# A change to a kernel

A Trainium2 kernel in Tile. Each change is traced through the code before it is run; then its result is given, and at the end why.

## The inputs

From the reference program:

~~~python
D_MODEL = 1024
BATCH = 1
SEQ = 512
DEPTH = 1
CTX_LEN = 256
GRID_W = 64
CONV_W = 1024
CONV_K = 31
LRU_W = 1024
LRU_HEADS = 16
LRU_HD = LRU_W // LRU_HEADS
LRU_CONV_K = 4
LRU_PAD = ((LRU_CONV_K - 1) // 2, LRU_CONV_K // 2)
LRU_C = 8.0
FFN_W = 2560
FFN_K = 3
N_MOD = 6
EPS = 1e-6
IN_W = 2 * CONV_W + 2 * LRU_W + 2 * D_MODEL
SPLIT_IN = (2 * CONV_W, 2 * CONV_W + LRU_W, 2 * CONV_W + 2 * LRU_W)
kernel_name = 'hybrid_conformer_rglru_prefix_dit'
_drawn_inputs = setup_inputs
def setup_inputs(seed: int = 0) -> dict:
    key = jax.random.key(seed)
    ks = jax.random.split(key, 32)
    def nrm(k, shape, scale):
        return jax.random.normal(k, shape, jnp.float32) * scale
    def gain(k, shape):
        return 1.0 + 0.05 * jax.random.normal(k, shape, jnp.float32)
    u = jax.random.uniform(ks[21], (DEPTH, 2, LRU_W), jnp.float32, minval=0.9, maxval=0.999)
    a = u ** (1.0 / LRU_C)
    lam = jnp.log(a) - jnp.log1p(-a)
    return {
        'x': nrm(ks[0], (BATCH, SEQ, D_MODEL), 1.0),
        'c': nrm(ks[1], (BATCH, D_MODEL), 1.0),
        'ctx': nrm(ks[2], (BATCH, CTX_LEN, D_MODEL), 1.0),
        'c_ctx': nrm(ks[3], (D_MODEL,), 1.0),
        'w_ada': nrm(ks[4], (DEPTH, D_MODEL, N_MOD * D_MODEL), 0.5 * D_MODEL ** -0.5),
        'b_ada': nrm(ks[5], (DEPTH, N_MOD * D_MODEL), 0.02),
        'g_pre_mix': gain(ks[6], (DEPTH, D_MODEL)),
        'g_post_mix': gain(ks[7], (DEPTH, D_MODEL)),
        'g_pre_ffn': gain(ks[8], (DEPTH, D_MODEL)),
        'g_post_ffn': gain(ks[9], (DEPTH, D_MODEL)),
        'w_in': nrm(ks[10], (DEPTH, D_MODEL, IN_W), D_MODEL ** -0.5),
        'dw_conv': nrm(ks[11], (DEPTH, CONV_K, CONV_W), CONV_K ** -0.5),
        'ln_conv_g': gain(ks[12], (DEPTH, CONV_W)),
        'ln_conv_b': nrm(ks[13], (DEPTH, CONV_W), 0.02),
        'w_proj_conv': nrm(ks[14], (DEPTH, CONV_W, D_MODEL), CONV_W ** -0.5),
        'lru_conv_w': nrm(ks[15], (DEPTH, LRU_CONV_K, LRU_W), LRU_CONV_K ** -0.5),
        'lru_conv_b': nrm(ks[16], (DEPTH, LRU_W), 0.02),
        'w_rgate': nrm(ks[17], (DEPTH, 2, LRU_HEADS, LRU_HD, LRU_HD), LRU_HD ** -0.5),
        'b_rgate': nrm(ks[18], (DEPTH, 2, LRU_W), 0.02),
        'w_igate': nrm(ks[19], (DEPTH, 2, LRU_HEADS, LRU_HD, LRU_HD), LRU_HD ** -0.5),
        'b_igate': nrm(ks[20], (DEPTH, 2, LRU_W), 0.02),
        'lru_lambda': lam,
        'w_proj_lru': nrm(ks[22], (DEPTH, LRU_W, D_MODEL), LRU_W ** -0.5),
        'w_out': nrm(ks[23], (DEPTH, D_MODEL, D_MODEL), D_MODEL ** -0.5),
        'w_up': nrm(ks[24], (DEPTH, D_MODEL, 2 * FFN_W), D_MODEL ** -0.5),
        'dw_ffn': nrm(ks[25], (DEPTH, FFN_K, FFN_K, 2 * FFN_W), 1.0 / FFN_K),
        'w_down': nrm(ks[26], (DEPTH, FFN_W, D_MODEL), FFN_W ** -0.5),
    }
def setup_inputs(seed=0):
    import zlib
    import numpy as np
    out = dict(_drawn_inputs(seed))
    spreads = {}
    factors = {'g_pre_mix': 3.248,
     'g_post_mix': 3.648,
     'g_pre_ffn': 2.975,
     'g_post_ffn': 3.782,
     'ln_conv_g': 24.687,
     'ln_conv_b': 59.267,
     'lru_conv_b': 2.753,
     'b_rgate': 26.615,
     'b_igate': 23.385}
    for name, (base, spread) in spreads.items():
        noise = np.random.default_rng([zlib.crc32(name.encode()), seed]).standard_normal(out[name].shape)
        drawn = base * np.exp(spread * noise) if base else spread * noise
        out[name] = __import__('jax').numpy.asarray(drawn.astype(out[name].dtype))
    for name, factor in factors.items():
        out[name] = (out[name] * factor).astype(out[name].dtype)
    return out
~~~

## The kernel

This version passes the check below. Parts that the changes do not touch are left out, as marked.

~~~python
from contextlib import ExitStack
import concourse.bass as bass
import concourse.tile as tile
from concourse import mybir
from concourse._compat import with_exitstack
from concourse.masks import make_identity
F32 = mybir.dt.float32
F32R = mybir.dt.float32r
AF = mybir.ActivationFunctionType
ALU = mybir.AluOpType
PSUM = bass.MemoryType.PSUM
D = 1024
NB = 8
T = 512
TC = 256
TA = T + TC
FW = 20
GW = 64
GH = T // GW
EPS = 1e-6
_COLS = [("b_ada", 48), ("g_pre_mix", 8), ("g_post_mix", 8), ("g_pre_ffn", 8), ("g_post_ffn", 8),
         ("ln_g", 8), ("ln_b", 8), ("lru_b", 8), ("b_r", 16), ("b_i", 16), ("lam", 16), ("c", 8), ("c_ctx", 8),
         ("lru_w", 32), ("dw31", 248), ("dw9", 360)]
_OFF = {}
# ... lines 25 to 28 left out
NP = _n
@with_exitstack
def backbone_kernel(es: ExitStack, tc: tile.TileContext, x, ctxt, par, wadq, wada, win, wgate, wpc, wpl, wout,
                    wup, wdn, out):
    nc = tc.nc
    V, S, G, PE = nc.vector, nc.scalar, nc.gpsimd, nc.tensor
    es.enter_context(tc.manual_schedule())
    const = es.enter_context(tc.tile_pool(name="const", bufs=1))
    ring = es.enter_context(tc.tile_pool(name="ring", bufs=1))
    tmp = es.enter_context(tc.tile_pool(name="tmp", bufs=4))
    st = es.enter_context(tc.tile_pool(name="st", bufs=4))
    pa = es.enter_context(tc.tile_pool(name="pa", bufs=1))
    pd = es.enter_context(tc.tile_pool(name="pd", bufs=1))
    es_g = ExitStack()
    pg = es_g.enter_context(tc.tile_pool(name="pg", bufs=1))
    ps_cv = es.enter_context(tc.tile_pool(name="ps_cv", bufs=2, space=PSUM))
    ps_mm = es.enter_context(tc.tile_pool(name="ps_mm", bufs=2, space=PSUM))
    P = const.tile([128, NP], F32, name="P")
    nc.sync.dma_start(out=P, in_=par)
    def col(name, i=0, n=None):
        o, w = _OFF[name]
        return P[:, o + i:o + (w if n is None else i + n)]
    idn = const.tile([128, 128], F32, name="idn")
    make_identity(nc, idn)
    ones = const.tile([128, 128], F32, name="ones")
    G.memset(ones, 1.0)
    mones = const.tile([128, 128], F32, name="mones")
    G.memset(mones, 1.0 / D)
    def flat(t):
        return t.rearrange("p a b -> p (a b)") if len(t.shape) == 3 else t
    def mm2(name):
        return ps_mm.tile([128, 1024], F32, tag="mm2", name=name)
    def mm1(name):
        return ps_mm.tile([128, 512], F32, tag="mm1", name=name)
    turn = [0]
    def mm_any(name):
        turn[0] += 1
        return mm1(name) if turn[0] % 2 else mm2(name)[:, 0:512]
    def cv_tile(name):
        return ps_cv.tile([128, 512], F32, tag="cv", name=name)
    def t_tile(name):
        return tmp.tile([128, 512], F32, tag="t", name=name)
    seq, index, raws, ready, pos = [], {}, {}, {}, {"dma": 0, "cvt": 0}
    def queue(key, src, shape, dst=None, raw=False):
        index[key] = len(seq)
        seq.append((src, shape, dst, raw))
    def dma_to(i):
        while pos["dma"] < min(len(seq), i + 1):
            n = pos["dma"]
            src, shape, _, _ = seq[n]
            if n < 5:
                raws[n] = pq.tile([128] + shape, F32, tag="wa", bufs=10, name="raw")
            else:
                raws[n] = ring.tile([128] + shape, F32, tag="raw", bufs=3, name="raw")
            nc.sync.dma_start(out=raws[n], in_=src)
            pos["dma"] += 1
    def cvt_to(i):
        while pos["cvt"] < min(len(seq), i + 1):
            n = pos["cvt"]
            dma_to(n)
            _, shape, dst, raw = seq[n]
            if raw:
                ready[n] = raws.pop(n)
            else:
                if dst is None:
                    hl = (ring.tile([128] + shape, F32R, tag="whi", bufs=4, name="whi"),
                          ring.tile([128] + shape, F32R, tag="wlo", bufs=4, name="wlo"))
                else:
                    hl = dst()
                t = raws.pop(n)
                S.activation(out=flat(hl[0]), in_=flat(t), func=AF.Copy)
                G.tensor_sub(flat(hl[1]), flat(t), flat(hl[0]))
                ready[n] = hl
            pos["cvt"] += 1
    def W(key, look=2, ahead=2):
        i = index[key]
        cvt_to(i + look)
        dma_to(i + look + ahead)
        return ready[i]
    def mm3(o, lh, ll, rh, rl, first, last):
        PE.matmul(o, lh, rh, start=first, stop=False)
        PE.matmul(o, lh, rl, start=False, stop=False)
        PE.matmul(o, ll, rh, start=False, stop=last)
    def split(src, hi, lo, eng=None):
        S.activation(out=hi, in_=src, func=AF.Copy)
        (eng or V).tensor_sub(lo, src, hi)
    def block(ps, w, rh, rl, ks=range(NB)):
        hi, lo = w
        for k in ks:
            mm3(ps, hi[:, k, :], lo[:, k, :], rh[:, k, :], rl[:, k, :], k == 0, k == NB - 1)
    def rstd_of(ss, name):
        sd = st.tile([128, 1], F32, tag="sd", name="sd" + name)
        S.activation(out=sd, in_=ss, func=AF.Sqrt, scale=1.0 / D, bias=EPS)
        r = st.tile([128, 1], F32, tag="rs", name="rs" + name)
        V.reciprocal(r, sd)
        return r
    es_r = ExitStack()
    ph = es_r.enter_context(tc.tile_pool(name="ph", bufs=1, side="right", reuse_waits="tile"))
    es_q = ExitStack()
    pq = es_q.enter_context(tc.tile_pool(name="pq", bufs=1, side="right", reuse_waits="tile"))
    xs = pg.tile([128, 4, D], F32, tag="g", name="xs")
    xnT = pd.tile([128, NB, T], F32, tag="d", name="xnT")
    Ahi = pa.tile([128, NB, T], F32R, name="Ahi")
    Alo = pa.tile([128, NB, T], F32R, name="Alo")
    chi = ph.tile([128, NB, TC], F32R, name="chi")
    clo = ph.tile([128, NB, TC], F32R, name="clo")
    xcT = pq.tile([128, NB, TC], F32, name="xcT")
    w0h = ph.tile([128, NB, 128], F32R, name="w0h")
    w0l = ph.tile([128, NB, 128], F32R, name="w0l")
    wb = [NB, 128]
    queue(("xr", 0), win[16], wb, lambda: (w0h, w0l))
    queue(("g", 0), win[8], wb)
    queue(("v", 0), win[0], wb)
    queue(("g", 1), win[9], wb)
    queue(("v", 1), win[1], wb)
    for b in range(1, NB):
        queue(("xr", b), win[16 + b], wb)
        queue(("gate", b - 1), wgate[b - 1], [4, 128])
        if b + 1 < NB:
            queue(("g", b + 1), win[9 + b], wb)
            queue(("v", b + 1), win[1 + b], wb)
    for b in range(NB):
        queue(("gt", b), win[24 + b], wb)
        if b == 1:
            queue(("gate", 7), wgate[7], [4, 128])
    for b in range(NB):
        queue(("gb", b), win[40 + b], wb)
        queue(("yb", b), wpl[b], wb)
    for b in range(NB):
        queue(("ga", b), win[32 + b], wb)
    for b in range(NB):
        queue(("ya", b), wpc[b], wb)
        queue(("wa", 3, b), wada[1, :, b, :], [D], raw=True)
        if 1 < b:
            queue(("wo", b - 2), wout[128 * b - 256:128 * b - 128, :], [D], lambda b=b: wo_dst(b - 2))
    for k in (6, 7):
        queue(("wo", k), wout[128 * k:128 * k + 128, :], [D], lambda k=k: wo_dst(k))
    for i in range(FW):
        for s in range(2):
            queue(("up", i, s), wup[i + FW * (1 - s)], wb, (lambda s=s: up_dst(s)) if i == 2 else None)
        if i == 3 or i >= 4 and i % 2 == 0:
            j = 0 if i == 3 else (i - 2) // 2
            queue(("dn", j), wdn[0, j], [2, 512])
    queue(("dn", 9), wdn[0, 9], [2, 512])
    def norm_a(src_rows, slot, junk):
        nc.sync.dma_start(out=slot, in_=src_rows)
        ss = st.tile([128, 1], F32, tag="ss", name="ss")
        S.activation(out=junk, in_=slot, func=AF.Square, accum_out=ss)
        r = rstd_of(ss, "x")
        V.tensor_scalar(out=slot, in0=slot, scalar1=r, scalar2=None, op0=ALU.mult)
    def norm_b(slot, dst):
        for h in range(2):
            ps = cv_tile("tp_ps")
            for k in range(4):
                PE.transpose(ps[:, 128 * k:128 * k + 128], slot[:, 512 * h + 128 * k:512 * h + 128 * k + 128], idn)
            V.tensor_copy(dst[:, 4 * h:4 * h + 4, :], ps.rearrange("p (k t) -> p k t", k=4))
    sT = const.tile([128, NB, 32], F32, name="sT")
    G.memset(sT, 0.0)
    for v, nm in ((0, "c"), (1, "c_ctx")):
        S.activation(out=sT[:, :, v:v + 1], in_=col(nm).unsqueeze(2), func=AF.Silu)
    xrp = []
    for i in range(2):
        t = ph.tile([128, 773], F32, name=f"xrp{i}")
        G.memset(t, 0.0)
        xrp.append(t)
    for t in range(5):
        if t < 4:
            norm_a(x[128 * t:128 * t + 128, :], xs[:, t, :], flat(Alo[:, 2 * t:2 * t + 2, :]))
        if t:
            norm_b(xs[:, t - 1, :], xnT[:, :, 128 * t - 128:128 * t])
    adl = const.tile([128, 48], F32, name="adl")
    adc = const.tile([128, 16], F32, name="adc")
    gsl = const.tile([128, 8], F32, name="gsl")
    gsc = const.tile([128, 8], F32, name="gsc")
    wq = {}
    def ada_load(q):
        for k2 in range(4):
            wq[q, k2] = pq.tile([128, 2, 512], F32, tag="wa", bufs=10, name="wa")
            nc.sync.dma_start(out=wq[q, k2], in_=wadq[q, :, 2 * k2:2 * k2 + 2, :])
    adp = {}
    def ada_mm(q):
        adp[q] = big = cv_tile("ada_ps")
        acc = big[:, 0:128]
        for k2 in range(4):
            w = wq[q, k2]
            for k in range(2):
                for j in range(4):
                    PE.matmul(acc[32 * j:32 * j + 32, :], sT[:, 2 * k2 + k, :], w[:, k, 128 * j:128 * j + 128],
                              start=k2 == 0 and k == 0, stop=k2 == 3 and k == 1)
        adp[q] = big, t_tile("R")
        V.tensor_copy(adp[q][1][:, 0:128], acc)
    def ada_h(q):
        big, R = adp[q]
        tp = big[:, 128:256]
        PE.transpose(tp, R[:, 0:128], idn)
        tv = tp.rearrange("p (m j v) -> p m j v", m=2, j=2)
        for v, dst, gs in ((0, adl, gsl), (1, adc, gsc)):
            V.tensor_add(dst[:, 0:16].rearrange("p (m b) -> p m b", m=2)[:, :, 2 * q:2 * q + 2], tv[:, :, :, v],
                         col("b_ada", 0, 16).rearrange("p (m b) -> p m b", m=2)[:, :, 2 * q:2 * q + 2])
            V.scalar_tensor_tensor(out=gs[:, 2 * q:2 * q + 2], in0=dst[:, 8 + 2 * q:10 + 2 * q], scalar=1.0,
                                   in1=col("g_pre_mix", 2 * q, 2), op0=ALU.add, op1=ALU.mult)
            if v == 0:
                hs = []
                for k in (2 * q, 2 * q + 1):
                    h = t_tile("h")
                    V.tensor_scalar(out=h, in0=xnT[:, k, :], scalar1=gsl[:, k:k + 1], scalar2=adl[:, k:k + 1],
                                    op0=ALU.mult, op1=ALU.add)
                    hs.append(h)
                for k, h in zip((2 * q, 2 * q + 1), hs):
                    split(h, Ahi[:, k, :], Alo[:, k, :])
    def ada_step(k, w, acc):
        s = sT[:, k, 0:1]
        if k == 0:
            V.tensor_scalar(out=acc, in0=w, scalar1=s, scalar2=None, op0=ALU.mult)
        else:
            V.scalar_tensor_tensor(out=acc, in0=w, scalar=s, in1=acc, op0=ALU.mult, op1=ALU.add)
    def ada_cols(m, acc, big=None):
        big = cv_tile("ada_cp") if big is None else big
        for j in range(4):
            PE.matmul(big[32 * j:32 * j + 32, 0:256], ones[:, 0:32], acc[:, 256 * j:256 * j + 256], start=True, stop=True)
        R = t_tile("R2")
        V.tensor_copy(R[:, 0:256], big[:, 0:256])
        tp = big[:, 256:512]
        for q in range(2):
            PE.transpose(tp[:, 128 * q:128 * q + 128], R[:, 128 * q:128 * q + 128], idn)
        V.tensor_add(adl[:, 8 * m:8 * m + 8].rearrange("p (j q) -> p j q", q=2),
                     tp.rearrange("p (q j v) -> p j q v", q=2, j=4)[:, :, :, 0],
                     col("b_ada", 8 * m, 8).rearrange("p (j q) -> p j q", q=2))
    def ada_rows(m, gain, dst, big=None):
        cl = adl[:, 8 * m:8 * m + 8]
        V.tensor_mul(cl, cl, col(gain))
        for n in range(2):
            dg = t_tile("dg")
            for j in range(4):
                V.tensor_scalar(out=dg[:, 128 * j:128 * j + 128], in0=idn, scalar1=cl[:, 4 * n + j:4 * n + j + 1],
                                scalar2=None, op0=ALU.mult)
            ps = cv_tile("row_ps") if big is None else big
            PE.matmul(ps, ones, dg, start=True, stop=True)
            S.activation(out=dst[:, 512 * n:512 * n + 512], in_=ps, func=AF.Copy)
    glu = pg.tile([128, NB, T + 30], F32, tag="g", name="glu")
    G.memset(glu[:, :, 0:15], 0.0)
    G.memset(glu[:, :, T + 15:T + 30], 0.0)
    n_glu = [0]
    def gate_act(ps):
        t = t_tile("tg")
        S.activation(out=t, in_=ps, func=AF.Tanh, scale=0.5)
        return t
    def gate_mul(t, ps, dst):
        V.scalar_tensor_tensor(out=dst, in0=t, scalar=1.0, in1=ps, op0=ALU.add, op1=ALU.mult)
    def glu_mul(t, ps, b):
        gate_mul(t, ps, glu[:, b, 15:15 + T])
        n_glu[0] = b + 1
# ... lines 281 to 284 left out
    def firsts(bl, qs):
        for q in qs:
            for n in bl:
                key, ps = first[n]
                block(ps, ready[index[key]], Ahi, Alo, (2 * q, 2 * q + 1))
# ... lines 290 to 310 left out
    xc_tok = [pq.tile([128, D], F32, tag="wa", bufs=10, name="xc_tok") for _ in range(2)]
# ... lines 312 to 318 left out
    for k in range(0, NB, 2):
        h = t_tile("h").rearrange("p (a t) -> p a t", a=2)
        for a in range(2):
            V.tensor_scalar(out=h[:, a, :], in0=xcT[:, k + a, :], scalar1=gsc[:, k + a:k + a + 1],
                            scalar2=adc[:, k + a:k + a + 1], op0=ALU.mult, op1=ALU.add)
        split(h, chi[:, k:k + 2, :], clo[:, k:k + 2, :])
    wa = [pq.tile([128, D], F32, tag="wa", bufs=10, name="wa2") for _ in range(NB)]
    for k in range(NB):
        nc.sync.dma_start(out=wa[k], in_=wada[0, :, k, :])
    firsts((1, 2, 0, 3, 4), (3,))
    cvt_to(6)
    shalf = const.tile([128, 16], F32, name="shalf")
    nshalf = const.tile([128, 16], F32, name="nshalf")
    y = const.tile([128, 16], F32, name="y")
    lam, e, w, z2 = col("lam"), P[:, _OFF["c"][0]:_OFF["c"][0] + 16], nshalf, shalf
    S.activation(out=e, in_=lam, func=AF.Abs)
    S.activation(out=e, in_=e, func=AF.Exp, scale=-1.0)
    G.tensor_scalar(out=w, in0=e, scalar1=2.0, scalar2=None, op0=ALU.add)
    V.reciprocal(w, w)
    G.tensor_mul(w, w, e)
    G.tensor_mul(z2, w, w)
    terms = [1.0 / (2 * i + 1) for i in range(9)]
    G.tensor_scalar(out=y, in0=z2, scalar1=terms[8], scalar2=terms[7], op0=ALU.mult, op1=ALU.add)
    for i in range(6, -1, -1):
        G.tensor_mul(y, y, z2)
        G.tensor_scalar(out=y, in0=y, scalar1=terms[i], scalar2=None, op0=ALU.add)
    G.tensor_mul(y, y, w)
    G.tensor_scalar(out=e, in0=lam, scalar1=-0.5, scalar2=0.0, op0=ALU.mult, op1=ALU.max)
    G.tensor_add(y, y, e)
    G.tensor_scalar(out=shalf, in0=y, scalar1=8.0, scalar2=None, op0=ALU.mult)
    G.tensor_scalar(out=nshalf, in0=y, scalar1=-8.0, scalar2=None, op0=ALU.mult)
    hb = P[:, _OFF["b_r"][0]:_OFF["b_r"][0] + 32]
    V.tensor_scalar(out=hb, in0=hb, scalar1=0.5, scalar2=None, op0=ALU.mult)
    V.tensor_scalar(out=col("dw31"), in0=col("dw31"), scalar1=0.5, scalar2=None, op0=ALU.mult)
    tb, tcc = gate_act(psB[0]), gate_act(psC[:, 512:1024])
    block(psA[:, T:TA], ready[0], chi, clo)
    for k in range(3):
        ada_step(k, wa[k], wa[0])
    glu_mul(tb, psB[1], 0)
    glu_mul(tcc, psC[:, 0:512], 1)
    ps1 = mm2("xr_ps")
    block(ps1[:, 0:T], W(("xr", 1), 1, 2), Ahi, Alo)
    for k in range(3, NB):
        ada_step(k, wa[k], wa[0])
    ada_cols(2, wa[0])
    es_q.close()
    pl = es_r.enter_context(tc.tile_pool(name="pl", bufs=2, side="right", reuse_waits="tile"))
    lacc = [None]
    def conv31():
        for b0 in range(0, NB, 2):
            while n_glu[0] < b0 + 2:
                yield False
            cv = {}
            for b in (b0, b0 + 1):
                cv[b] = cv_tile("cv31")
                V.tensor_scalar(out=cv[b], in0=glu[:, b, 15:15 + T], scalar1=col("dw31", 31 * b + 15, 1), scalar2=None,
                                op0=ALU.mult)
                yield True
            for k in [i for i in range(1, 31) if i != 15] + [0]:
                for b in (b0, b0 + 1):
                    V.scalar_tensor_tensor(out=cv[b] if k else glu[:, b, 0:T], in0=glu[:, b, k:k + T],
                                           scalar=col("dw31", 31 * b + k, 1), in1=cv[b], op0=ALU.mult, op1=ALU.add)
                    yield True
            if b0 == 2:
                lacc[0] = st.tile([128, T], F32, tag="lnacc", bufs=1, name="lnsum")
                G.tensor_add(lacc[0], glu[:, 0, 0:T], glu[:, 1, 0:T])
            elif b0:
                ln_add(b0 - 2)
        ln_add(NB - 2)
    def ln_add(b0):
        for b in (b0, b0 + 1):
            G.tensor_add(lacc[0], lacc[0], glu[:, b, 0:T])
    rec = pd.tile([128, NB, T], F32, tag="d", name="rec")
    filler = conv31()
    def fill(n):
        for _ in range(n):
            if not next(filler, False):
                return
    xcs, lru = {}, {}
    def xr_post(b, ps):
        pad = xrp[b % 2]
        S.activation(out=pad[:, 1:1 + T], in_=ps[:, 0:T], func=AF.Copy)
        S.activation(out=pad[:, 515:515 + TC], in_=ps[:, T:TA], func=AF.Copy)
        lw = [col("lru_w", 4 * b + k, 1) for k in range(4)]
        xw = pl.tile([128, 770], F32, tag="xw", bufs=1, name="xw")
        S.activation(out=xw, in_=pad[:, 0:770], func=AF.Identity, scale=lw[0], bias=col("lru_b", b, 1))
        for k in (1, 2):
            V.scalar_tensor_tensor(out=xw, in0=pad[:, k:k + 770], scalar=lw[k], in1=xw, op0=ALU.mult, op1=ALU.add)
            fill(1)
        xc = pl.tile([128, TA], F32, tag="xc", name="xc")
        V.scalar_tensor_tensor(out=xc[:, 0:T], in0=pad[:, 3:3 + T], scalar=lw[3], in1=xw[:, 0:T],
                               op0=ALU.mult, op1=ALU.add)
        V.scalar_tensor_tensor(out=xc[:, T:TA], in0=pad[:, 517:517 + TC], scalar=lw[3], in1=xw[:, 514:770],
                               op0=ALU.mult, op1=ALU.add)
        xcs[b] = xc
    def xc_split(b):
        xh = pl.tile([128, TA], F32R, tag="xh", bufs=1, name="xh")
        xl = pl.tile([128, TA], F32R, tag="xl", bufs=1, name="xl")
        split(xcs[b], xh, xl, G)
        xcs[b] = (xcs[b], xh, xl)
    def gates(b, d):
        _, xh, xl = xcs[b]
        gh, gl = ready[index["gate", b]]
        for q in range(2):
            ps = mm2("gate_ps")
            for a0, a1 in ((0, T), (T, TA)):
                mm3(ps[:, a0:a1], gh[:, 2 * d + q, :], gl[:, 2 * d + q, :], xh[:, a0:a1], xl[:, a0:a1], True, True)
            lru[b, d, q] = ps
    def gates_act(b, d):
        i = 8 * d + b
        for q in range(2):
            t = pl.tile([128, TA], F32, tag=f"tg{q}", name=f"tg{q}")
            S.activation(out=t, in_=lru[b, d, q][:, 0:TA], func=AF.Tanh, scale=0.5, bias=hb[:, 16 * q + i:16 * q + i + 1])
            lru[b, d, q] = t
        tr, ti = lru[b, d, 0], lru[b, d, 1]
        a = pl.tile([128, TA], F32, tag="a", name="a")
        S.activation(out=a, in_=tr, func=AF.Exp, scale=nshalf[:, i:i + 1], bias=nshalf[:, i:i + 1])
        S.activation(out=tr, in_=tr, func=AF.Tanh, scale=shalf[:, i:i + 1], bias=shalf[:, i:i + 1])
        e2 = pl.tile([128, TA], F32, tag="e2", name="e2")
        G.tensor_mul(e2, a, a)
        lru[b, d] = (a, e2)
    def gates_dve(b, d):
        tr, ti = lru[b, d, 0], lru[b, d, 1]
        a, e2 = lru[b, d]
        V.scalar_tensor_tensor(out=ti, in0=ti, scalar=1.0, in1=xcs[b][0], op0=ALU.add, op1=ALU.mult)
        fill(1)
        V.scalar_tensor_tensor(out=e2, in0=e2, scalar=1.0, in1=tr, op0=ALU.add, op1=ALU.mult)
    def scans_act(b):
        for d in range(2):
            e2 = lru[b, d][1]
            S.activation(out=e2, in_=e2, func=AF.Sqrt, scale=0.25)
    def scans(b):
        u = []
        for d in range(2):
            (V, G)[d].tensor_mul(lru[b, d, 1], lru[b, d, 1], lru[b, d][1])
            u.append(lru[b, d, 1])
        av = [lru[b, d][0] for d in range(2)]
        hf, hb = lru[b, 0, 0], lru[b, 1, 0]
        V.tensor_tensor_scan(hf[:, T:TA], av[0][:, T:TA], u[0][:, T:TA], 0.0, ALU.mult, ALU.add)
        V.tensor_tensor_scan(rec[:, b, :], av[0][:, 0:T], u[0][:, 0:T], hf[:, TA - 1:TA], ALU.mult, ALU.add)
        V.tensor_tensor_scan(hb[:, TA - 1::-1], av[1][:, TA - 1::-1], u[1][:, TA - 1::-1], 0.0, ALU.mult, ALU.add)
        G.tensor_add(rec[:, b, :], rec[:, b, :], hb[:, 0:T])
    gts = {}
    def gt_block(b):
        gts[b] = mm2("gt_ps")[:, 0:512] if b in (4, 5) else mm1("gt_ps")
        block(gts[b], W(("gt", b)), Ahi, Alo)
    def gt_act(b):
        t = t_tile("ge")
        S.activation(out=t, in_=gts[b], func=AF.Gelu_apprx_tanh)
        gts[b] = t
    def gt_post(b):
        t = gts[b]
        V.tensor_mul(t, t, rec[:, b, :])
        split(t, rgh[:, b, :], rgl[:, b, :], G)
# ... lines 473 to 475 left out
    for b in range(1, NB):
        w = W(("xr", b))
        if b == 1:
            ps = ps1
        else:
            ps = mm2("xr_ps")
            block(ps[:, 0:T], w, Ahi, Alo)
        if b >= 2:
            scans_act(b - 2)
        block(ps[:, T:TA], w, chi, clo)
        if pend is not None:
            glu_mul(*pend)
            pend = None
        if b >= 2:
            scans(b - 2)
        fill(4)
        W(("gate", b - 1))
        if b == 1:
            psg = mm1("g_ps")
            block(psg, W(("g", 2)), Ahi, Alo)
        gates(b - 1, 0)
        xr_post(b, ps)
        gates_act(b - 1, 0)
        if b == 1:
            tg = gate_act(psg)
        elif b + 1 < NB:
            psg = mm1("g_ps")
            block(psg, W(("g", b + 1)), Ahi, Alo)
            tg = gate_act(psg)
        else:
            gt_block(0)
        gates(b - 1, 1)
        gates_dve(b - 1, 0)
        gates_act(b - 1, 1)
        xc_split(b)
        fill(2)
        if b + 1 < NB:
            psv = mm1("v_ps")
            block(psv, W(("v", b + 1)), Ahi, Alo)
            pend = (tg, psv, b + 1)
        else:
            gt_block(1)
        gates_dve(b - 1, 1)
        fill(4)
    W(("gate", 7), 2)
    scans_act(NB - 2)
    gt_act(0)
    gt_act(1)
    gates(7, 0)
    scans(NB - 2)
    gt_block(2)
    gates_act(7, 0)
    fill(2)
    gates(7, 1)
    gt_block(3)
# ... lines 531 to 541 left out
    pw1 = es_o.enter_context(tc.tile_pool(name="pw1", bufs=1, side="right", reuse_waits="tile"))
    es_s = ExitStack()
    prs = es_s.enter_context(tc.tile_pool(name="prs", bufs=1, side="right", reuse_waits="tile"))
    psa = es_s.enter_context(tc.tile_pool(name="psa", bufs=1, side="right", reuse_waits="tile"))
    rgh = prs.tile([128, NB, T], F32R, tag="h", name="rgh")
    rgl = prs.tile([128, NB, T], F32R, tag="l", name="rgl")
    for b in range(4):
        gt_post(b)
    for b in (6, 7):
        gt_block(b)
        gt_act(b - 2)
        gt_post(b - 2)
        fill(5)
    gt_act(6)
    gt_post(6)
    yb = None
    for b in range(NB):
        psg, ps = mm_any("gb_ps"), mm_any("yb_ps")
        block(psg, W(("gb", b)), Ahi, Alo)
        if b == 0:
            gt_act(NB - 1)
            gt_post(NB - 1)
            yb = pd.tile([128, NB, T], F32, tag="d", name="yb")
        fill(7)
        t = gate_act(psg)
        block(ps, W(("yb", b)), rgh, rgl)
        gate_mul(t, ps, yb[:, b, :])
        fill(7)
    gs2 = const.tile([128, 8], F32, name="gs2")
    ggb = pw1.tile([128, D], F32, name="ggb")
    ggb2 = const.tile([128, D], F32, name="ggb2")
    sa = psa.tile([128, NB, T], F32, name="sa")
    sq2 = [None, None]
    def ga_block(b):
        ps = mm_any("ga_ps")
        block(ps, W(("ga", b)), Ahi, Alo)
        S.activation(out=sa[:, b, :], in_=ps, func=AF.Tanh, scale=0.5)
    was = {}
    def ada_dma(k):
        n = k if k < 6 else k - 5
        was[k] = pw1.tile([128, D], F32, tag=f"wo{n // 2}{'hl'[n % 2]}", name="wa")
        nc.sync.dma_start(out=was[k], in_=wada[2, :, k, :])
    for b in range(3):
        ga_block(b)
        fill(7)
    fill(1000)
    cvt_to(index["ga", 5])
    for k in range(6):
        ada_dma(k)
    mean = cv_tile("mean")
    PE.matmul(mean, mones, lacc[0], start=True, stop=True)
    for b in range(NB):
        u = glu[:, b, 0:T]
        V.tensor_sub(u, u, mean)
        if b == 0:
            t = st.tile([128, T], F32, tag="lnacc", bufs=1, name="lnsq")
        else:
            t = ggb[:, 0:T] if b == 1 else t_tile("sq")
        S.activation(out=t, in_=u, func=AF.Square)
        if b < 2:
            sq2[b] = t
        elif b % 2:
            G.tensor_add(sq2[1], sq2[1], t)
        else:
            V.tensor_add(sq2[0], sq2[0], t)
    ga_block(3)
    ga_block(4)
    var = cv_tile("var")
    for i in range(2):
        PE.matmul(var, mones, sq2[i], start=i == 0, stop=i == 1)
    rl = st.tile([128, T], F32, tag="lnacc", bufs=1, name="lnrstd")
    S.activation(out=rl, in_=var, func=AF.Sqrt, bias=EPS)
    V.reciprocal(rl, rl)
    slh = prs.tile([128, NB, T], F32R, tag="h", name="slh")
    sll = prs.tile([128, NB, T], F32R, tag="l", name="sll")
    ga_block(5)
    for b in range(NB):
        u = glu[:, b, 0:T]
        V.tensor_mul(u, u, rl)
        S.activation(out=u, in_=u, func=AF.Silu, scale=col("ln_g", b, 1), bias=col("ln_b", b, 1))
        if b:
            u = glu[:, b - 1, 0:T]
            split(u, slh[:, b - 1, :], sll[:, b - 1, :])
        if b == 3:
            ga_block(6)
    u = glu[:, NB - 1, 0:T]
    split(u, slh[:, NB - 1, :], sll[:, NB - 1, :])
    ga_block(7)
    for k in range(NB):
        ada_step(k, was[k], was[0])
        if 0 < k < 3:
            ada_dma(k + 5)
    wog = pg.tile([128, 4, D], F32R, tag="g", name="wog")
    def wo_dst(k):
        if k < 3:
            return (pw1.tile([128, D], F32R, tag=f"wo{k}h", name=f"wo{k}h"),
                    pw1.tile([128, D], F32R, tag=f"wo{k}l", name=f"wo{k}l"))
        if k < 5:
            return wog[:, 2 * k - 6, :], wog[:, 2 * k - 5, :]
        if k < 6:
            return (ring.tile([128, D], F32R, tag="whi", bufs=4, name="whi"),
                    ring.tile([128, D], F32R, tag="wlo", bufs=4, name="wlo"))
        return pw2.tile([128, D], F32R, name=f"wo{k}h"), pw2.tile([128, D], F32R, name=f"wo{k}l")
    def up_dst(s):
        return (wog[:, 2 * s, :].rearrange("p (a b) -> p a b", a=NB),
                wog[:, 2 * s + 1, :].rearrange("p (a b) -> p a b", a=NB))
    def ya_post(b, ps):
        t = t_tile("mm")
        V.scalar_tensor_tensor(out=t, in0=sa[:, b, :], scalar=1.0, in1=ps, op0=ALU.add, op1=ALU.mult)
        V.tensor_add(t, t, yb[:, b, :])
        split(t, Ahi[:, b, :], Alo[:, b, :])
    for b in range(NB):
        ps = mm_any("ya_ps")
        block(ps, W(("ya", b), 4 if b < 6 else 5 if b < 7 else 1, 1), slh, sll)
        if b == 0:
            ada_cols(4, was[0])
        ya_post(b, ps)
        ada_step(b, ready.pop(index["wa", 3, b]), ggb)
    V.scalar_tensor_tensor(out=gs2, in0=adl[:, 32:40], scalar=1.0, in1=col("g_pre_ffn"), op0=ALU.add, op1=ALU.mult)
    es_s.close()
    es_2 = ExitStack()
    pw2 = es_2.enter_context(tc.tile_pool(name="pw2", bufs=1, side="right", reuse_waits="tile"))
    px = es_2.enter_context(tc.tile_pool(name="px", bufs=2, side="right", reuse_waits="tile"))
    cvt_to(index["wo", 7])
    ada_cols(3, ggb)
    ada_rows(2, "g_post_mix", ggb)
    x2 = pd.tile([128, 4, D], F32, tag="d", name="x2")
    nc.sync.dma_start(out=x2, in_=x.rearrange("(t p) d -> p t d", p=128))
    xns = {}
    def proj(t):
        sl = slice(128 * t, 128 * t + 128)
        ps = mm2("y_ps")
        for k in range(NB):
            wh, wl = ready[index["wo", k]]
            for n in range(2):
                ns = slice(512 * n, 512 * n + 512)
                mm3(ps[:, ns], Ahi[:, k, sl], Alo[:, k, sl], wh[:, ns], wl[:, ns], k == 0, k == NB - 1)
        return ps
    def norm2(t, ps):
        jk = px.tile([128, D], F32, tag="jk", bufs=1, name="jk")
        xw = px.tile([128, D], F32, tag="xw", name="xw2")
        ss = st.tile([128, 1], F32, tag="ss", name="ssy")
        S.activation(out=jk, in_=ps, func=AF.Square, scale=0.5, accum_out=ss)
        V.scalar_tensor_tensor(out=xw, in0=ps, scalar=0.5, in1=ggb, op0=ALU.mult, op1=ALU.mult)
        r = rstd_of(ss, "y")
        V.scalar_tensor_tensor(out=x2[:, t, :], in0=xw, scalar=r, in1=x2[:, t, :], op0=ALU.mult, op1=ALU.add)
        ss = st.tile([128, 1], F32, tag="ss", name="ssx2")
        S.activation(out=jk, in_=x2[:, t, :], func=AF.Square, accum_out=ss)
        r = rstd_of(ss, "h")
        V.tensor_scalar(out=xw, in0=x2[:, t, :], scalar1=r, scalar2=None, op0=ALU.mult)
        xns[t] = xw
    def h2(t):
        sl = slice(128 * t, 128 * t + 128)
        for h in range(2):
            hf = px.tile([128, 4, 128], F32, tag="hf", name="hf")
            tp = cv_tile("h2_ps")
            for k in range(4):
                PE.transpose(tp[:, 128 * k:128 * k + 128], xns[t][:, 512 * h + 128 * k:512 * h + 128 * k + 128], idn)
# ... lines 700 to 713 left out
        ps = proj(t)
# ... lines 715 to 723 left out
        ps = None if i == 0 else mm2("up_ps")
# ... lines 725 to 731 left out
    pz = es.enter_context(tc.tile_pool(name="pz", bufs=1, side="right", reuse_waits="tile"))
    zall = pz.tile([128, 4, GH + 2, GW + 2], F32, tag="z", name="zall")
    G.memset(zall, 0.0)
    zp = [zall[:, i] for i in range(4)]
    def down(i, w, dst, tbs, first, last):
        hi, lo = w
        for t in tbs:
            sl = slice(128 * t, 128 * t + 128)
            mm3(dst[t], ach[:, i, sl], acl[:, i, sl], hi[:, i % 2, :], lo[:, i % 2, :], first, last)
    def down1(i):
        down(i, W(("dn", i // 2)), dn, range(4), i == 0, i == FW - 1)
    zz, cc, fo = {}, {}, {}
    def up_post(i, s, ps):
        z = zp[(2 * i + s) % 4]
        S.activation(out=z[:, 1:1 + GH, 1:1 + GW], in_=ps.rearrange("p (r c) -> p r c", c=GW), func=AF.Copy)
        c = pz.tile([128, GH, GW], F32, tag="cc", bufs=2, name="cc")
        S.activation(out=c, in_=ps.rearrange("p (r c) -> p r c", c=GW), func=AF.Copy,
                     scale=col("dw9", 9 * (i + FW * (1 - s)) + 4, 1))
        zz[i, s], cc[i, s] = z, c
    def act_silu(i):
        S.activation(out=fo[i, 0], in_=fo[i, 0], func=AF.Silu)
    def act_mul(i):
        V.tensor_mul(fo[i, 0], fo[i, 0], fo[i, 1])
        S.activation(out=ach[:, i, :], in_=fo[i, 0], func=AF.Copy)
    def act_lo(i):
        V.tensor_sub(acl[:, i, :], fo[i, 0], ach[:, i, :])
    def conv9(i, hooks):
        cv = [cv_tile("cv9").rearrange("p (r c) -> p r c", c=GW) for _ in range(2)]
# ... lines 760 to 777 left out
    pact = es.enter_context(tc.tile_pool(name="pact", bufs=1, side="right", reuse_waits="tile"))
    ach = pact.tile([128, FW, T], F32R, name="ach")
    acl = pact.tile([128, FW, T], F32R, name="acl")
# ... lines 781 to 804 left out
    w2 = pz.tile([128, 4, 512], F32R, tag="z", name="w2")
    def w2_dst(j):
        if 2 <= j <= 5:
            o = 2 * (j - 2)
            return Ahi[:, o:o + 2, :], Alo[:, o:o + 2, :]
        return w2[:, 0:2, :], w2[:, 2:4, :]
    for j in range(10):
        queue(("d2", j), wdn[1, j], [2, 512], (lambda j=j: w2_dst(j)) if 2 <= j <= 6 else None)
        if j < NB:
            queue(("wa", 5, j), wada[3, :, j, :], [D], raw=True)
    for j in range(2):
        queue(("d2", j + 10), wdn[1, j], [2, 512])
    d2 = [mm1("d2a") for _ in range(2)] + [cv_tile("d2b") for _ in range(2)]
    def final(t):
        ss = st.tile([128, 2], F32, tag="ss2", name="ssf")
        for n, ps in enumerate((dn[t], d2[t])):
            jk = t_tile("jk")
            S.activation(out=jk, in_=ps, func=AF.Square, accum_out=ss[:, n:n + 1])
        s1 = st.tile([128, 1], F32, tag="ss", name="ssum")
        V.tensor_add(s1, ss[:, 0:1], ss[:, 1:2])
        r = rstd_of(s1, "f")
        for n, ps in enumerate((dn[t], d2[t])):
            ns = slice(512 * n, 512 * n + 512)
            o = t_tile("o")
            V.scalar_tensor_tensor(out=o, in0=ps, scalar=r, in1=ggb2[:, ns], op0=ALU.mult, op1=ALU.mult)
            V.tensor_add(o, o, x2[:, t, ns])
            nc.sync.dma_start(out=out[128 * t:128 * t + 128, ns], in_=o)
    for j in range(10):
        w = W(("d2", j), min(4, index["d2", 10] - index["d2", j]))
        if j < NB:
            ada_step(j, ready.pop(index["wa", 5, j]), ggb2)
        for i in (2 * j, 2 * j + 1):
            down(i, w, d2, range(3), i == 0, i == FW - 1)
    cvt_to(index["d2", 10])
    ada_cols(5, ggb2, d2[3])
    ada_rows(5, "g_post_ffn", ggb2, d2[3])
    order = list(range(2, 12))
    for n, j in enumerate(order):
        for i in (2 * j % FW, 2 * j % FW + 1):
            down(i, W(("d2", j), 0, 0), d2, (3,), n == 0 and i % 2 == 0, n == 9 and i % 2 == 1)
        if n < 3:
            final(n)
        if n == 6:
            cvt_to(index["d2", 11])
    final(3)
def _layout(inp):
    import numpy as np
    g = {k: np.asarray(v) for k, v in inp.items()}
    def vec(a):
        return a.reshape(-1, 128).T
    def taps(a):
        k = a.shape[0]
        return a.reshape(k, -1, 128).transpose(2, 1, 0).reshape(128, -1)
    def blocks(w):
        n = w.shape[1] // 128
        return w.reshape(NB, 128, n, 128).transpose(2, 1, 0, 3)
    src = {"b_ada": vec(g["b_ada"][0]), "g_pre_mix": vec(g["g_pre_mix"][0]), "g_post_mix": vec(g["g_post_mix"][0]),
           "g_pre_ffn": vec(g["g_pre_ffn"][0]), "g_post_ffn": vec(g["g_post_ffn"][0]), "ln_g": vec(g["ln_conv_g"][0]),
           "ln_b": vec(g["ln_conv_b"][0]), "lru_b": vec(g["lru_conv_b"][0]), "b_r": vec(g["b_rgate"][0].reshape(-1)),
           "b_i": vec(g["b_igate"][0].reshape(-1)), "lam": vec(g["lru_lambda"][0].reshape(-1)), "c": vec(g["c"][0]),
           "c_ctx": vec(g["c_ctx"]), "lru_w": taps(g["lru_conv_w"][0]), "dw31": taps(g["dw_conv"][0]),
           "dw9": taps(g["dw_ffn"][0].reshape(9, -1))}
    par = np.concatenate([src[n] for n, _ in _COLS], axis=1)
    a6 = g["w_ada"][0].reshape(NB, 128, 6, 4, 2, 128)
    wadq = a6[:, :, 0:2].transpose(3, 1, 0, 2, 4, 5).reshape(4, 128, NB, 512)
    wada = g["w_ada"][0].reshape(NB, 128, 6, D).transpose(2, 1, 0, 3)[2:]
    wg = np.zeros((8, 128, 4, 128), a6.dtype)
    for q, w in enumerate((g["w_rgate"][0], g["w_igate"][0])):
# ... lines 873 to 881 left out
_OUTS = [((T, D), "float32")]
def kernel(**inputs):
# ... lines 884 to 890 left out
    for name, a in _layout(inputs).items():
        arrays[f"in_{name}_dram"] = a
        args.append(nc.dram_tensor(f"in_{name}_dram", a.shape, _mybir.dt.from_np(a.dtype), kind="ExternalInput").ap())
    for i, (shape, dtype) in enumerate(_OUTS):
        dt = _mybir.dt.from_np(_np.dtype(dtype))
        args.append(nc.dram_tensor(f"out_{i}_dram", shape, dt, kind="ExternalOutput").ap())
# ... lines 897 to 901 left out
~~~

## The check

Each version is built for the chip and then run in the instruction-level simulator with its race detector on. The run must end, and the outputs must be finite and agree with the reference within bounds. A version can fail by a data race, a semaphore race, a deadlock, NaN or inf, wrong values, a read of memory that it has not written, or a refusal by the build. The simulator fills memory that was never written with NaN and refuses most reads of bytes that still belong to an earlier tile. Tile gives a tile its slot at its first write; tiles of one tag take their slots in the order in which the code first writes them, while other ready work may be reordered; a deadlock over slots is found when the kernel is built.

## Change 1, to the kernel above

~~~diff
--- before.py
+++ after.py
@@ -147,6 +147,8 @@
         if b + 1 < NB:
             queue(("g", b + 1), win[9 + b], wb)
             queue(("v", b + 1), win[1 + b], wb)
+        for k in range(2 * b - 4, 2 * b - 2) if 2 <= b <= 5 else ():
+            queue(("wa", 3, k), wada[1, :, k, :], [D], raw=True)
     for b in range(NB):
         queue(("gt", b), win[24 + b], wb)
         if b == 1:
@@ -158,7 +160,6 @@
         queue(("ga", b), win[32 + b], wb)
     for b in range(NB):
         queue(("ya", b), wpc[b], wb)
-        queue(("wa", 3, b), wada[1, :, b, :], [D], raw=True)
         if 1 < b:
             queue(("wo", b - 2), wout[128 * b - 256:128 * b - 128, :], [D], lambda b=b: wo_dst(b - 2))
     for k in (6, 7):
@@ -198,6 +199,7 @@
             norm_b(xs[:, t - 1, :], xnT[:, :, 128 * t - 128:128 * t])
     adl = const.tile([128, 48], F32, name="adl")
     adc = const.tile([128, 16], F32, name="adc")
+    ggb = const.tile([128, D], F32, name="ggb")
     gsl = const.tile([128, 8], F32, name="gsl")
     gsc = const.tile([128, 8], F32, name="gsc")
     wq = {}
@@ -353,28 +355,31 @@
     tb, tcc = gate_act(psB[0]), gate_act(psC[:, 512:1024])
     block(psA[:, T:TA], ready[0], chi, clo)
     for k in range(3):
-        ada_step(k, wa[k], wa[0])
+        ada_step(k, wa[k], ggb)
     glu_mul(tb, psB[1], 0)
     glu_mul(tcc, psC[:, 0:512], 1)
     ps1 = mm2("xr_ps")
     block(ps1[:, 0:T], W(("xr", 1), 1, 2), Ahi, Alo)
     for k in range(3, NB):
-        ada_step(k, wa[k], wa[0])
-    ada_cols(2, wa[0])
+        ada_step(k, wa[k], ggb)
     es_q.close()
     pl = es_r.enter_context(tc.tile_pool(name="pl", bufs=2, side="right", reuse_waits="tile"))
     lacc = [None]
     def conv31():
         for b0 in range(0, NB, 2):
-            while n_glu[0] < b0 + 2:
+            while n_glu[0] < b0 + 2 or b0 == 6 and off["k"] < 2 * n_off:
                 yield False
             cv = {}
             for b in (b0, b0 + 1):
                 cv[b] = cv_tile("cv31")
-                V.tensor_scalar(out=cv[b], in0=glu[:, b, 15:15 + T], scalar1=col("dw31", 31 * b + 15, 1), scalar2=None,
-                                op0=ALU.mult)
+                if b0 == 6:
+                    V.scalar_tensor_tensor(out=cv[b], in0=glu[:, b, 15:15 + T], scalar=col("dw31", 31 * b + 15, 1),
+                                           in1=off["acc"][:, 512 * b - 3072:512 * b - 2560], op0=ALU.mult, op1=ALU.add)
+                else:
+                    V.tensor_scalar(out=cv[b], in0=glu[:, b, 15:15 + T], scalar1=col("dw31", 31 * b + 15, 1),
+                                    scalar2=None, op0=ALU.mult)
                 yield True
-            for k in [i for i in range(1, 31) if i != 15] + [0]:
+            for k in [i for i in range(1, 31 - n_off * (b0 == 6)) if i != 15] + [0]:
                 for b in (b0, b0 + 1):
                     V.scalar_tensor_tensor(out=cv[b] if k else glu[:, b, 0:T], in0=glu[:, b, k:k + T],
                                            scalar=col("dw31", 31 * b + k, 1), in1=cv[b], op0=ALU.mult, op1=ALU.add)
@@ -388,6 +393,18 @@
     def ln_add(b0):
         for b in (b0, b0 + 1):
             G.tensor_add(lacc[0], lacc[0], glu[:, b, 0:T])
+    n_off = 12
+    off = {"k": 0}
+    def offload(n):
+        for _ in range(min(n, 2 * n_off - off["k"])):
+            k, b = 30 - off["k"] // 2, 6 + off["k"] % 2
+            sc = col("dw31", 31 * b + k, 1)
+            a = off["acc"][:, 512 * b - 3072:512 * b - 2560]
+            o = a if k == 30 else off["prod"][:, 512 * b - 3072:512 * b - 2560]
+            S.activation(out=o, in_=glu[:, b, k:k + T], func=AF.Copy, scale=sc)
+            if k != 30:
+                G.tensor_add(a, a, o)
+            off["k"] += 1
     rec = pd.tile([128, NB, T], F32, tag="d", name="rec")
     filler = conv31()
     def fill(n):
@@ -504,6 +521,8 @@
             tg = gate_act(psg)
         else:
             gt_block(0)
+        if b == 1:
+            ada_cols(2, ggb)
         gates(b - 1, 1)
         gates_dve(b - 1, 0)
         gates_act(b - 1, 1)
@@ -516,7 +535,14 @@
         else:
             gt_block(1)
         gates_dve(b - 1, 1)
-        fill(4)
+        if 2 <= b <= 5:
+            cvt_to(index["wa", 3, 2 * b - 3])
+            for k in (2 * b - 4, 2 * b - 3):
+                ada_step(k, ready.pop(index["wa", 3, k]), ggb)
+        else:
+            fill(4)
+        if b == 6:
+            ada_cols(3, ggb, mm1("ada_cp"))
     W(("gate", 7), 2)
     scans_act(NB - 2)
     gt_act(0)
@@ -545,6 +571,8 @@
     psa = es_s.enter_context(tc.tile_pool(name="psa", bufs=1, side="right", reuse_waits="tile"))
     rgh = prs.tile([128, NB, T], F32R, tag="h", name="rgh")
     rgl = prs.tile([128, NB, T], F32R, tag="l", name="rgl")
+    off["acc"] = pw1.tile([128, D], F32, tag="wo2h", name="off_acc")
+    off["prod"] = pw1.tile([128, D], F32, tag="wo2l", name="off_prod")
     for b in range(4):
         gt_post(b)
     for b in (6, 7):
@@ -552,6 +580,7 @@
         gt_act(b - 2)
         gt_post(b - 2)
         fill(5)
+        offload(2)
     gt_act(6)
     gt_post(6)
     yb = None
@@ -563,74 +592,86 @@
             gt_post(NB - 1)
             yb = pd.tile([128, NB, T], F32, tag="d", name="yb")
         fill(7)
+        offload(2)
         t = gate_act(psg)
         block(ps, W(("yb", b)), rgh, rgl)
         gate_mul(t, ps, yb[:, b, :])
         fill(7)
+        offload(2)
     gs2 = const.tile([128, 8], F32, name="gs2")
-    ggb = pw1.tile([128, D], F32, name="ggb")
-    ggb2 = const.tile([128, D], F32, name="ggb2")
     sa = psa.tile([128, NB, T], F32, name="sa")
     sq2 = [None, None]
-    def ga_block(b):
-        ps = mm_any("ga_ps")
-        block(ps, W(("ga", b)), Ahi, Alo)
-        S.activation(out=sa[:, b, :], in_=ps, func=AF.Tanh, scale=0.5)
+    gap = {}
+    def ga_mm(b, ks=range(NB)):
+        if b not in gap:
+            gap[b] = mm_any("ga_ps"), W(("ga", b))
+        block(*gap[b], Ahi, Alo, ks)
+    def ga_act(b):
+        S.activation(out=sa[:, b, :], in_=gap[b][0], func=AF.Tanh, scale=0.5)
     was = {}
     def ada_dma(k):
-        n = k if k < 6 else k - 5
-        was[k] = pw1.tile([128, D], F32, tag=f"wo{n // 2}{'hl'[n % 2]}", name="wa")
+        was[k] = pw1.tile([128, D], F32, tag=f"wo{k // 2 % 2}{'hl'[k % 2]}", name="wa")
         nc.sync.dma_start(out=was[k], in_=wada[2, :, k, :])
-    for b in range(3):
-        ga_block(b)
+    def ada4(ks):
+        for k in ks:
+            ada_step(k, was[k], ggb)
+            if k < 4:
+                ada_dma(k + 4)
+    for b in range(4):
+        ga_mm(b)
+        if b:
+            ga_act(b - 1)
         fill(7)
     fill(1000)
-    cvt_to(index["ga", 5])
-    for k in range(6):
+    for k in range(4):
         ada_dma(k)
     mean = cv_tile("mean")
     PE.matmul(mean, mones, lacc[0], start=True, stop=True)
+    ga_act(3)
+    ga_mm(4)
+    ga_mm(5, range(4))
+    sq = prs.tile([128, NB, T], F32, tag="l", name="sq")
     for b in range(NB):
         u = glu[:, b, 0:T]
         V.tensor_sub(u, u, mean)
-        if b == 0:
-            t = st.tile([128, T], F32, tag="lnacc", bufs=1, name="lnsq")
-        else:
-            t = ggb[:, 0:T] if b == 1 else t_tile("sq")
-        S.activation(out=t, in_=u, func=AF.Square)
-        if b < 2:
-            sq2[b] = t
-        elif b % 2:
-            G.tensor_add(sq2[1], sq2[1], t)
-        else:
-            V.tensor_add(sq2[0], sq2[0], t)
-    ga_block(3)
-    ga_block(4)
-    var = cv_tile("var")
-    for i in range(2):
-        PE.matmul(var, mones, sq2[i], start=i == 0, stop=i == 1)
-    rl = st.tile([128, T], F32, tag="lnacc", bufs=1, name="lnrstd")
-    S.activation(out=rl, in_=var, func=AF.Sqrt, bias=EPS)
-    V.reciprocal(rl, rl)
+        S.activation(out=sq[:, b, :], in_=u, func=AF.Square)
+        if b > 1 and b % 2:
+            G.tensor_add(sq[:, 1, :], sq[:, 1, :], sq[:, b, :])
+        if b > 2 and b % 2:
+            V.tensor_add(sq[:, 0, :], sq[:, 0, :], sq[:, b - 1, :])
+    big = cv_tile("var")
+    for t in range(4):
+        for i in range(2):
+            PE.matmul(big[:, t:t + 1], sq[:, i, 128 * t:128 * t + 128], mones[:, 0:1], start=i == 0, stop=i == 1)
+    ga_mm(5, range(4, NB))
+    rv = st.tile([128, 4], F32, tag="rv", bufs=1, name="rv")
+    S.activation(out=rv, in_=big[:, 0:4], func=AF.Sqrt, bias=EPS)
+    V.reciprocal(rv, rv)
+    dg = t_tile("dg")
+    for t in range(4):
+        V.tensor_scalar(out=dg[:, 128 * t:128 * t + 128], in0=idn, scalar1=rv[:, t:t + 1], scalar2=None, op0=ALU.mult)
+    rl = cv_tile("rstd")
+    PE.matmul(rl, ones, dg, start=True, stop=True)
+    ga_mm(6)
     slh = prs.tile([128, NB, T], F32R, tag="h", name="slh")
     sll = prs.tile([128, NB, T], F32R, tag="l", name="sll")
-    ga_block(5)
+    def ln_lo(b):
+        V.tensor_sub(sll[:, b, :], glu[:, b, 0:T], slh[:, b, :])
     for b in range(NB):
         u = glu[:, b, 0:T]
         V.tensor_mul(u, u, rl)
         S.activation(out=u, in_=u, func=AF.Silu, scale=col("ln_g", b, 1), bias=col("ln_b", b, 1))
-        if b:
-            u = glu[:, b - 1, 0:T]
-            split(u, slh[:, b - 1, :], sll[:, b - 1, :])
+        S.activation(out=slh[:, b, :], in_=u, func=AF.Copy)
+        if b > 1:
+            ln_lo(b - 2)
         if b == 3:
-            ga_block(6)
-    u = glu[:, NB - 1, 0:T]
-    split(u, slh[:, NB - 1, :], sll[:, NB - 1, :])
-    ga_block(7)
-    for k in range(NB):
-        ada_step(k, was[k], was[0])
-        if 0 < k < 3:
-            ada_dma(k + 5)
+            ga_mm(7)
+        if b == 5:
+            cvt_to(index["ya", 0])
+    ln_lo(6)
+    ln_lo(7)
+    for b in range(4, NB):
+        ga_act(b)
     wog = pg.tile([128, 4, D], F32R, tag="g", name="wog")
     def wo_dst(k):
         if k < 3:
@@ -652,18 +693,18 @@
         split(t, Ahi[:, b, :], Alo[:, b, :])
     for b in range(NB):
         ps = mm_any("ya_ps")
-        block(ps, W(("ya", b), 4 if b < 6 else 5 if b < 7 else 1, 1), slh, sll)
-        if b == 0:
-            ada_cols(4, was[0])
+        block(ps, W(("ya", b), 1 if b < 2 else 2 if b < 6 else 3 if b < 7 else 1, 1), slh, sll)
+        if b < 3:
+            ada4(range(3 * b, min(NB, 3 * b + 3)))
         ya_post(b, ps)
-        ada_step(b, ready.pop(index["wa", 3, b]), ggb)
+        if b == 3:
+            ada_cols(4, ggb)
     V.scalar_tensor_tensor(out=gs2, in0=adl[:, 32:40], scalar=1.0, in1=col("g_pre_ffn"), op0=ALU.add, op1=ALU.mult)
     es_s.close()
     es_2 = ExitStack()
     pw2 = es_2.enter_context(tc.tile_pool(name="pw2", bufs=1, side="right", reuse_waits="tile"))
     px = es_2.enter_context(tc.tile_pool(name="px", bufs=2, side="right", reuse_waits="tile"))
     cvt_to(index["wo", 7])
-    ada_cols(3, ggb)
     ada_rows(2, "g_post_mix", ggb)
     x2 = pd.tile([128, 4, D], F32, tag="d", name="x2")
     nc.sync.dma_start(out=x2, in_=x.rearrange("(t p) d -> p t d", p=128))
@@ -826,18 +867,18 @@
         for n, ps in enumerate((dn[t], d2[t])):
             ns = slice(512 * n, 512 * n + 512)
             o = t_tile("o")
-            V.scalar_tensor_tensor(out=o, in0=ps, scalar=r, in1=ggb2[:, ns], op0=ALU.mult, op1=ALU.mult)
+            V.scalar_tensor_tensor(out=o, in0=ps, scalar=r, in1=ggb[:, ns], op0=ALU.mult, op1=ALU.mult)
             V.tensor_add(o, o, x2[:, t, ns])
             nc.sync.dma_start(out=out[128 * t:128 * t + 128, ns], in_=o)
     for j in range(10):
         w = W(("d2", j), min(4, index["d2", 10] - index["d2", j]))
         if j < NB:
-            ada_step(j, ready.pop(index["wa", 5, j]), ggb2)
+            ada_step(j, ready.pop(index["wa", 5, j]), ggb)
         for i in (2 * j, 2 * j + 1):
             down(i, w, d2, range(3), i == 0, i == FW - 1)
     cvt_to(index["d2", 10])
-    ada_cols(5, ggb2, d2[3])
-    ada_rows(5, "g_post_ffn", ggb2, d2[3])
+    ada_cols(5, ggb, d2[3])
+    ada_rows(5, "g_post_ffn", ggb, d2[3])
     order = list(range(2, 12))
     for n, j in enumerate(order):
         for i in (2 * j % FW, 2 * j % FW + 1):
~~~

### Trace

1. Hunks in order.
- Queue: `("wa",3,k)` raw loads move from beside `ya` to after `("v",b+1)` for b=2..5, k=0..7 (ring tag "raw", bufs=3).
- `ggb` becomes a const tile; it replaces `wa[0]`, the pw1 `ggb`, `was[0]` and `ggb2` as accumulator.
- `ada_cols(2, ...)` moves from before `es_q.close()` to inside the `xr` loop at b == 1; PSUM tag "cv", tmp tag "t".
- `conv31`: for b0 == 6 it waits for `off["k"]`, starts from `off["acc"]` and drops 12 taps; `offload` makes those taps on S and G.
- Loop tail: `ada_step`s replace `fill(4)` for b=2..5; `ada_cols(3, ggb, mm1("ada_cp"))` at b == 6.
- pw1 tags wo2h/wo2l hold acc/prod; `ada_dma` uses wo0/wo1 only.
- `ga_mm`/`ga_act` are separated; the variance uses `sq` (prs tag "l"), a per-token column, and a broadcast matmul in "cv".
- `ada4` in the `ya` loop, with lookaheads 1, 2 and 3; `ggb` in the tail.

2. Queue, b=2: order is xr2, gate1, g3, v3, wa0, wa1, xr3, gate2. `W(("v",3))` has look 2, so wa0 and wa1 become ready, and ahead 2 issues loads for xr3 and gate2. Could raw's 3 slots jam? wa0, wa1 and xr3 fill them; gate2's load waits for wa0, which `ada_step` reads at the end of the same trip. That V instruction needs no later load. At b=5, k=6,7 behave alike, and `whi` holds no more than before, because raw entries take no hi/lo pair. Closed.

3. Contents of `ggb`: m=2 steps k=0..7 come first, with k == 0 overwriting; `ada_cols(2)` reads at b == 1; m=3 starts at b == 2, eight steps end at b == 5, `ada_cols(3)` reads at b == 6. m=4 runs in ya trips 0, 1, 2 with ranges 0-2, 3-5, 6-7, and is read at b == 3; then `ada_rows(2)` writes it. m=5 comes after the last `norm2`. Each overwrite follows the last read in code and Tile's access tracking orders them. wada planes 0,1,2,3 are m=2,3,4,5. Consistent.

4. `ada_cols(2, ggb)` at b == 1: which bank does it get? No `big` is passed, so `big = cv_tile("ada_cp") if big is None else big` takes tag "cv", `bufs=2`. Who holds the two slots then? `glu_mul(tcc, psC[:, 0:512], 1)` set `n_glu[0]` to 2 before the loop, so the b0 = 0 guard `n_glu[0] < b0 + 2` is false. The `fill(4)` in trip b=1 therefore takes four yields; `xr_post` adds two more through `fill(1)`. At most six taps of 60 have been written out by these printed fills when `ada_cols(2)` is reached.

5. Could the filler have finished b0 = 0 earlier? That needs 62 yields; the printed fills before this line make 6. The hidden lines 473 to 475 precede the loop and are not guessed at. On the printed lines, both cv tiles are live, with accesses still to come until tap 0, `out=cv[b] if k else glu[:, b, 0:T]`, which reads `in1=cv[b]`.

6. Following the wait: the first write of "ada_cp" is `PE.matmul(big[32 * j:32 * j + 32, 0:256], ...)`. It needs `cv[0]`'s slot, free only after tap 0 on V. The next V instruction in `ada_cols` is `V.tensor_copy(R[:, 0:256], big[:, 0:256])`, which needs that matmul. The remaining taps are emitted later on V: `fill(1)` in `gates_dve`, `fill(2)`, the `fill(4)` at the end of the trip, then trips 2 onwards. The kernel runs under `tc.manual_schedule()`. In the written V order the copy stands before tap 0: copy waits for matmul, matmul waits for the slot, slot waits for tap 0, tap 0 stands behind the copy. The Trainium skill's PSUM page says the VectorE queue is strict FIFO, so the queue itself cannot pass the copy.

7. Could another order break the circle? Only if V's taps were hoisted before the copy while building; those taps depend on glu 0, 1 and P only, so data alone does not forbid it. With manual scheduling the written order is what stands, so the cycle remains. Contrast: `ada_cols(3, ggb, mm1("ada_cp"))` avoids "cv" while the conv runs, and `ada_cols(5, ggb, d2[3])` reuses a live tile. In the old code `ada_cols(2, wa[0])` ran before `filler = conv31()` existed, so "cv" was free.

8. `offload`: k index 0 and 1 give tap 30 for b=6,7, written to acc columns 0:512 and 512:1024; index 12 is tap 24; index 22, 23 are tap 19. The conv keeps 15, 1..18 and 0. 19+12 = 31 taps. Calls: 2+2 in the (6,7) trips, then 4 per gb trip, so 24 is reached at gb trip 4, before `fill(1000)`. `glu` 6 and 7 are complete after trip b=7's `glu_mul`. acc is written by tap 30 before any `G.tensor_add`. All operands are SBUF, legal on G. No taps lost.

9. `ada_cols(3)` with mm1 at b == 6: psg for 7 has been read by `gate_act`, psv for 7 stays live; the third mm1 tile takes psg's slot, and needs nothing later. No circle there.

10. Variance: b = 3,5,7 add sq[b] into sq[1] on G and sq[b-1] into sq[0] on V; all eight blocks are covered. The four single-column groups run one after another; `first_mm` clears bits, not data, as the PSUM page states, so finished columns survive. `rv` is [128,4], the diagonals times ones broadcast it. `sll` takes tag "l" after `sq` is read. `ga_mm(5)` in two halves starts at k == 0 only, in another bank. Tiles ga4..7 hold two mm1 and two mm2 slots, released by `ga_act` before ya. Values hold.

11. pw1 tags: was[4..7] reuse wo0/wo1 after was[0..3] are read; `W(("ya",2), 2, 1)` allocates wo0 after k=4,5 were read in trip 1; wo1 follows in trip 3, after k=6,7. No circle.

12. Weighing: the one fault is step 6, met at loop trip b=1, a circle over the two "cv" slots that the written V order makes certain; the sole escape is reordering during the build. Forecast: a deadlock, found when the slots are assigned.

Verdict before the run: it deadlocks (chance of passing: 12 in 100).

### Result

The version deadlocked.

~~~text
DeadlockException: Deadlock detected!
Tile raw_983 (needed by I-984, InstDMACopy from kernel.py::83) is waiting for a slot of tag 'raw' (without tag= or offset=, a tile's tag is its name) of pool 'ring' (bufs=3); all of that tag's slots are held by raw_830, raw_837, raw_946.
Tile ada_cp_899 (needed by I-900, InstMatmult from kernel.py::250) is waiting for a slot of tag 'cv' of pool 'ps_cv' (bufs=2); all of that tag's slots are held by cv31_780, cv31_783.
If the tiles on a line above must be live at the same time, raise bufs= for their tag or give some of them another tag.
  line 938, in kernel: with _tile.TileContext(nc) as tc:
~~~

## Trying a fix

Steps 4 to 6 found it: ada_cp_899 needs a "cv" slot; cv31_780 and cv31_783 hold both. raw_984's line follows: raw_830 (gate 1) awaits its Copy on S, written behind gates_act(0, 1), which reads the result of gates(0, 1), behind that matmul. ada_cols(2) needs a non-"cv" bank, such as mm1.

~~~diff
--- before.py
+++ after.py
@@ -523,5 +523,5 @@
             gt_block(0)
         if b == 1:
-            ada_cols(2, ggb)
+            ada_cols(2, ggb, mm1("ada_cp"))
         gates(b - 1, 1)
         gates_dve(b - 1, 0)
~~~

At b == 1 psg has been read by gate_act and psv is not made yet, so ada_cp can take the other mm1 slot. psv then takes psg's slot, and the next g_ps waits only for reads by V written earlier. PE goes on to gates(0, 1), which also frees the raw chain. No space is added. What remains is a later fault that this one hid, or an mm1 tile in left-out lines; both look unlikely. Chance of passing: 82 in 100.

The patched version passed the check.

The run confirms that moving `ada_cp` to tag "mm1" ends the wait. The tile that the try calls raw_984 is `raw_983` in the message; I-984 is the load that needs it. The patched version was not run on a chip. The patch cures the fault for the check, adds no order beyond what an mm1 slot asks, and keeps the change. It gives up one "mm1" slot for a short while at b == 1. Another place is before `filler = conv31()`, where `ada_cols(2, ggb)` would find no conv tile; no run tested it.

## Why change 1 failed

The deciding rule comes from the code and the message together: under `tc.manual_schedule()`, a tile that needs a slot cannot stand ahead of the instructions that free it, when code between them on those instructions' engine waits for that tile. Under `tc.manual_schedule()` the written order on V stands.

Before the change, `ada_cols(2, wa[0])` was written before `filler = conv31()` existed, so no conv tile could hold a "cv" slot.

On a chip. The build stops while the instructions are being ordered, so no program exists and nothing reaches a chip.

The trace in hindsight. Steps 4 to 6 decided it: both "cv" slots held by the first conv pair, then the copy on V ahead of tap 0.

Recounted, these hold: 62 yields for a pair, six from the printed fills before the call, 24 offloaded taps reached at gb trip 4, and 19 + 12 = 31 taps.

Step 5 set the left-out lines 473 to 475 aside. The 61st yield writes tap 0 of `cv[0]`, so fills there would have had to add 55 yields to free even one slot, and the message shows that they did not. Step 7's doubt about reordering during the build is settled: no taps were hoisted.

Step 2 closed the "raw" ring. The message lists that tag too, but the patched version keeps that queue and passed, so it is no independent fault.

To carry over. When a helper that allocates a PSUM tile is moved into a loop where a generator keeps all slots of that tag open across trips, count the instructions emitted before the call. Then check whether those that free a slot are written behind one that waits for the new tile.
